# A change to a kernel

A Trainium2 kernel in raw Bass. Each change is traced through the code before it is run; then its result is given, and at the end why.

## The inputs

From the reference program:

~~~python
D_MODEL = 1024
BATCH = 1
SEQ = 512
DEPTH = 2
DEC_BATCH = 8
DEC_SEQ = 8
PAST_LEN = 4096
PAGE_SIZE = 128
N_META = 16
N_MIXERS = 2
SC_WIDTH = 3
CF_WIDTH = 31
D_SC = D_MODEL
D_CF = D_MODEL
N_GROUPS = 4
EXPERTS_PER_GROUP = 8
N_EXPERTS = N_GROUPS * EXPERTS_PER_GROUP
TOP_K = 2
D_EXPERT = D_MODEL // 4
ALPHA = float((2 * DEPTH) ** 0.25)
BETA = float((8 * DEPTH) ** -0.25)
N_A = (DEPTH + 1) // 2
N_B = DEPTH // 2
LN_EPS = 1e-5
kernel_name = "hybrid_shortconv_conformer_hmoe_step"
_drawn_inputs = setup_inputs
def setup_inputs(seed: int = 0) -> dict:
    key = jax.random.key(seed)
    ks = jax.random.split(key, 32)
    f32 = jnp.float32
    nrm = lambda k, shape, s: jax.random.normal(k, shape, f32) * s
    d, F = D_MODEL, D_EXPERT
    return {
        "x_prompt": nrm(ks[0], (BATCH, SEQ, d), 1.0),
        "x_sample": nrm(ks[1], (DEC_BATCH, DEC_SEQ, d), 1.0),
        "state_conv_a": nrm(ks[2], (N_A, DEC_BATCH, SC_WIDTH - 1, D_SC), 1.0),
        "state_conv_b": nrm(ks[3], (N_B, DEC_BATCH, CF_WIDTH - 1, D_CF), 1.0),
        "meta_tokens": nrm(ks[4], (N_META, d), 1.0),
        "sc_w_in": nrm(ks[5], (N_A, d, 3 * D_SC), d ** -0.5),
        "sc_conv_w": nrm(ks[6], (N_A, SC_WIDTH, D_SC), SC_WIDTH ** -0.5),
        "sc_w_out": nrm(ks[7], (N_A, D_SC, d), BETA * D_SC ** -0.5),
        "cf_w_pw1": nrm(ks[8], (N_B, d, 2 * D_CF), d ** -0.5),
        "cf_b_pw1": nrm(ks[9], (N_B, 2 * D_CF), 0.02),
        "cf_conv_w": nrm(ks[10], (N_B, CF_WIDTH, D_CF), CF_WIDTH ** -0.5),
        "cf_conv_b": nrm(ks[11], (N_B, D_CF), 0.02),
        "cf_ln_g": 1.0 + nrm(ks[12], (N_B, D_CF), 0.02),
        "cf_ln_b": nrm(ks[13], (N_B, D_CF), 0.02),
        "cf_w_pw2": nrm(ks[14], (N_B, D_CF, d), BETA * D_CF ** -0.5),
        "cf_b_pw2": nrm(ks[15], (N_B, d), 0.02),
        "ln1_g": 1.0 + nrm(ks[16], (DEPTH, d), 0.02),
        "ln1_b": nrm(ks[17], (DEPTH, d), 0.02),
        "ln2_g": 1.0 + nrm(ks[18], (DEPTH, d), 0.02),
        "ln2_b": nrm(ks[19], (DEPTH, d), 0.02),
        "rt_group_w": nrm(ks[20], (DEPTH, d, N_GROUPS), d ** -0.5),
        "rt_group_b": nrm(ks[21], (DEPTH, N_GROUPS), 0.01),
        "rt_expert_w": nrm(ks[22], (DEPTH, d, N_EXPERTS), d ** -0.5),
        "rt_expert_b": nrm(ks[23], (DEPTH, N_EXPERTS), 0.01),
        "moe_w_gate": nrm(ks[24], (DEPTH, N_EXPERTS, d, F), d ** -0.5),
        "moe_w_up": nrm(ks[25], (DEPTH, N_EXPERTS, d, F), d ** -0.5),
        "moe_w_down": nrm(ks[26], (DEPTH, N_EXPERTS, F, d), BETA * F ** -0.5),
    }
def setup_inputs(seed=0):
    import zlib
    import numpy as np
    out = dict(_drawn_inputs(seed))
    spreads = {}
    factors = {'cf_conv_b': 5.497,
     'cf_ln_g': 17.641,
     'cf_ln_b': 37.373,
     'cf_b_pw2': 16.217,
     'rt_group_b': 114.414,
     'rt_expert_b': 6.693}
    for name, (base, spread) in spreads.items():
        noise = np.random.default_rng([zlib.crc32(name.encode()), seed]).standard_normal(out[name].shape)
        drawn = base * np.exp(spread * noise) if base else spread * noise
        out[name] = __import__('jax').numpy.asarray(drawn.astype(out[name].dtype))
    for name, factor in factors.items():
        out[name] = (out[name] * factor).astype(out[name].dtype)
    return out
~~~

## The kernel

This version passes the check below. Parts that the changes do not touch are left out, as marked.

~~~python
from contextlib import ExitStack
import concourse.bass as bass
from concourse import mybir
ALU = mybir.AluOpType
ACT = mybir.ActivationFunctionType
F32 = mybir.dt.float32
F32R = mybir.dt.float32r
I32 = mybir.dt.int32
U32 = mybir.dt.uint32
BF16 = mybir.dt.bfloat16
AX = mybir.AxisListType.X
P = 128
# ... lines 13 to 15 left out
def build_decoder_step(nc, x_prompt, x_sample, state_a, state_b, meta, sc_w_in, sc_conv_w, sc_w_out,
# ... lines 17 to 19 left out
    _, SEQ, D = x_prompt.shape
    NS, DS, _ = x_sample.shape
    META = meta.shape[0]
    DEPTH, E, _, F = w_gate.shape
    G = rg_w.shape[2]
    EG = E // G
    KA, KB = sc_conv_w.shape[1], cf_conv_w.shape[1]
    HA, HB = KA - 1, KB - 1
    NP = META + SEQ
    T = NP + NS * DS
    NT = -(-T // P)
    ROWS = [min(P, T - t * P) for t in range(NT)]
    C = D // P
# ... lines 33 to 42 left out
    R = P // 2
# ... lines 44 to 60 left out
    with ExitStack() as ctx:
        def sb(name, shape, dt=F32):
            return ctx.enter_context(nc.sbuf_tensor(name, shape, dt))
        def sem(name):
            return ctx.enter_context(nc.semaphore(name))
        ps = ctx.enter_context(nc.psum_tensor("ps", [P, 8, BANK], F32))
        B_TURN, B_RANK, B_LOGIT = 6, 4, 5
# ... lines 68 to 75 stand in the diff
        assert C * T + DIAGS * P + C * SB >= SLOT
        at = SHARED * SLOT
# ... lines 78 to 83 left out
        KC = C // 2
# ... lines 85 to 92 left out
        w_hi = rounded("w_hi", [P, 2, KC, P], 2 * C * T)
        w_lo = rounded("w_lo", [P, 2, KC, P], 2 * C * T + 2 * KC * P)
        work = arena[:, ARENA - WORK:ARENA]
# ... lines 96 to 102 stand in the diff
        ones16 = sb("ones16", [P, P], BF16)
        before16 = sb("before16", [P, P], BF16)
        pick16 = sb("pick16", [P, NT, E], BF16)
        ident = sb("ident", [P, P])
        keep_h = sb("keep_h", [P, P])
        ones = sb("ones", [P, P])
        eps = sb("eps", [P, 1])
# ... lines 110 to 115 stand in the diff
        r_goh = sb("r_goh", [P, NT, G])
        pick = sb("pick", [P, 2, NT, E])
        gates = sb("gates", [P, 2, NT])
# ... lines 119 to 140 left out
        mv = sb("mv", [P, NT, 2])
        sd = sb("sd", [P, NT, 2])
# ... lines 143 to 149 left out
        at = C * T
# ... lines 151 to 175 left out
        xT = work[:, D:2 * D].rearrange("p (k n) -> p k n", n=P)
# ... lines 177 to 180 left out
        at = 0
# ... lines 182 to 193 left out
        at = C * T
        gate_y = [[arena[:, at + (2 * t + c) * P:at + (1 + 2 * t + c) * P] for c in range(2)] for t in range(NT)]
        assert C * T + 2 * NT * P <= 2 * NCH * UNIT
# ... lines 197 to 202 stand in the diff
        r_over = work[:, 1536:1536 + E * CAP].rearrange("p (e i) -> p e i", i=CAP)
# ... lines 204 to 214 left out
        x_dram = nc.dram_tensor("x_rows_dram", (T, D), F32).ap()
        y_dram = nc.dram_tensor("y_rows_dram", (PAIRS, D), F32).ap()
        def sc_tap(k, j): return cvec[:, k * C + j:k * C + j + 1]
        def bias_a(j): return cvec[:, KA * C + j:KA * C + j + 1]
        def bias_g(j): return cvec[:, KA * C + C + j:KA * C + C + j + 1]
# ... lines 220 to 231 stand in the diff
        x_stored = sem("x_stored")
# ... lines 233 to 236 left out
        rows_act = sem("rows_act")
# ... lines 238 to 243 left out
        mixer_slots_used = sem("mixer_slots_used")
        h_turned = sem("h_turned")
        hT_act, hT_dve = sem("hT_act"), sem("hT_dve")
# ... lines 247 to 256 left out
        state_turned, state_act, state_out = sem("state_turned"), sem("state_act"), sem("state_out")
        proj_done, z_done = sem("proj_done"), sem("z_done")
# ... lines 259 to 261 left out
        ln_gained, ln_done = sem("ln_gained"), sem("ln_done")
        logits_done, logits_read = sem("logits_done"), sem("logits_read")
        exp_in, exp_out = sem("exp_in"), sem("exp_out")
# ... lines 265 to 267 left out
        step_s = sem("dve_step")
        pool_step = sem("pool_step")
        L = range(DEPTH)
# ... lines 271 to 286 left out
        NWIN, NWOUT = C // WIN_BLOCKS, 2
# ... lines 288 to 328 left out
        def record(engine, s, first=0, n=2):
# ... lines 330 to 335 left out
        def _(sp):
# ... lines 337 to 341 left out
            def mixer_pieces(layer, i):
                n = SEQ_MIX[layer] + i
                s = slot(n)
                if layer == 0 and i < NWIN:
                    w = WIN_BLOCKS * P
                    v = s[:, 0:C * 3 * w].rearrange("p (k g c) -> p k g c", k=C, g=3)
                    src = sc_w_in[0].rearrange("(p k) (g c) -> p k g c", k=C, g=3)
                    return [(v[:, :, to, :], src[:, :, g, i * w:(i + 1) * w]) for to, g in ((0, 1), (1, 2), (2, 0))]
                if layer == 1 and i < NPW:
                    nb = min(PW_BLOCKS, C - i * PW_BLOCKS)
                    v = s[:, 0:C * 2 * nb * P].rearrange("p (k g c) -> p k g c", k=C, g=2)
                    src = cf_w1[0].rearrange("(p k) (g c) -> p k g c", k=C, g=2)
                    c0 = i * PW_BLOCKS * P
                    return [(v[:, :, to, :], src[:, :, g, c0:c0 + nb * P]) for to, g in ((0, 1), (1, 0))]
                half = i - (NWIN if layer == 0 else NPW)
# ... lines 357 to 359 left out
            def load_expert(layer, r, number=None):
# ... lines 361 to 369 left out
                for dst, src in ((s[:, 0:u], w_gate[layer, e1].rearrange("e (p k) f -> p (e k f)", k=C)),
                                 (s[:, u:2 * u], w_up[layer, e1].rearrange("e (p k) f -> p (e k f)", k=C)),
                                 (s[:, 2 * u:3 * u], w_down[layer, e1].rearrange("e (p k) d -> p (e k d)", k=FK))):
                    sp.dma_start(dst, src, **cond).then_inc(slot_loaded[r % SLOTS], 16)
            def wait_copied(layer, upto):
                duos = (upto + 1) // 2
                sp.wait_ge(gu_ready[layer], NCH * duos + 1)
                sp.wait_ge(dn_ready[layer], FK * duos + 1)
            def pass_on(n):
                sp.wait_ge(slot_loaded[place(n)], given[place(n)])
# ... lines 380 to 387 stand in the diff
                sp.dma_start(lnp[:, 0, :], ln1_g[0].partition_broadcast(P)).then_inc(lnp_loaded, 16)
                sp.dma_start(lnp[:, 1, :], ln1_b[0].partition_broadcast(P)).then_inc(lnp_loaded, 16)
            for layer in L:
                if layer > 0:
                    sp.wait_ge(tab_ready, layer)
                for i in range(MIX_SLOTS[layer] + SLOTS):
# ... lines 394 to 397 left out
                    if place(n) == SHARED:
                        sp.wait_ge(mixer_slots_used, sum(MIX_SLOTS[:layer + 1]))
                    if m is not None and place(n) != SHARED:
# ... lines 401 to 404 left out
                        else:
                            used = sum(MIX_SLOTS[:layer]) + m - SEQ_MIX[layer] + 1
                            sp.wait_ge(mixer_slots_used, used)
                    if n == 1:
                        for t in range(NT):
                            sp.wait_ge(h_loaded[t], 16 if 0 < t < NT - 1 else 32)
# ... lines 411 to 418 left out
                sp.wait_ge(tab_ready, layer + 1)
                base = list(given)
                with sp.Fori(1, E // SLOTS) as g:
                    for r in range(SLOTS):
                        behind = (r - LAG) % SLOTS
                        sofar = g * 48 - 48 + base[behind] if r < LAG else g * 48 + base[behind]
                        sp.wait_ge(slot_loaded[behind], sofar)
                        sp.sem_inc(weights_ready, 1)
# ... lines 427 to 434 left out
            for t in range(NT):
                sp.wait_ge(ln_done, NT * (2 * DEPTH - 1) + t + 1)
# ... lines 437 to 439 left out
                sp.dma_start(y_prompt[0, r0:r0 + hi - lo, :], h[lo:hi, t, :]).then_inc(out_stored, 16)
                if t == NT - 1:
                    sp.dma_start(y_sample.rearrange("s t d -> (s t) d"), h[META:ROWS[t], t, :]).then_inc(out_stored, 16)
            sp.wait_ge(out_stored, 16 * (NT + 1))
        @block.scalar
        def _(act):
# ... lines 446 to 452 left out
            def load_ln_params(i):
                gp, bp = ((ln1_g, ln1_b), (ln2_g, ln2_b))[i % 2]
                act.dma_start(lnp[:, 0, :], gp[i // 2].partition_broadcast(P)).then_inc(lnp_loaded, 16)
                act.dma_start(lnp[:, 1, :], bp[i // 2].partition_broadcast(P)).then_inc(lnp_loaded, 16)
# ... lines 457 to 467 stand in the diff
                last.then_inc(hT_act, 1)
            def split_hi(p):
                act.wait_ge(weights_ready, p.n + 1)
                for c in range(2):
# ... lines 472 to 474 left out
                    nc.scalar.copy(w_hi[:, i % 2], raw_chunk(p, c)).then_inc(w_hi_ready, 1)
            def scale_h(t, signal):
                nc.scalar.mul(h[0:ROWS[t], t, :], h[0:ROWS[t], t, :], ALPHA).then_inc(signal, 1)
            def deviation(m):
                t, n = m % NT, ROWS[m % NT]
                act.wait_ge(var_ready, m + 1)
                nc.scalar.activation(sd[0:n, t, 0:1], mv[0:n, t, 1:2], ACT.Sqrt, bias=eps[0:n, 0:1]).then_inc(sd_ready, 1)
# ... lines 482 to 489 left out
            def experts(l):
                act.wait_ge(tab_ready, l + 1)
                last = last_duo(act)
                def copy_xT(s):
                    act.wait_ge(x_turned[l], s + 1)
                    nc.scalar.copy(xT_e.rearrange("p (b k) n -> p b (k n)", b=2),
                                   ps[:, B_TURN:B_TURN + 2, :]).then_inc(xT_ready[l], 1)
# ... lines 497 to 527 left out
            for p in PRODUCTS[0]:
                split_hi(p)
                if p.index == 1:
                    act.wait_ge(rows_turned, 1)
                    nc.scalar.copy(cvec[:], ps[:, B_ROWS, 0:NV + KB * C])
                    nc.scalar.copy(hist_a[:].rearrange("p c n -> p (c n)"),
                                   ps[:, B_ROWS + 1, 0:C * NS * HA]).then_inc(rows_act, 1)
# ... lines 535 to 543 left out
                nc.scalar.copy(c_sb[j % 2].rearrange("p (a n) -> p a n", a=2),
                               ps[:, pair:pair + 2, 0:HALF]).then_inc(c_copied, 1)
            state_rows(0, SA)
            act.dma_start(new_a_prompt[0, 0], stage[0:HA, :]).then_inc(state_out, 16)
# ... lines 548 to 578 stand in the diff
                act.wait_ge(ln_done, (i + 2) * NT)
                load_ln_params(i + 2)
# ... lines 581 to 598 left out
                def keep_state(j, new):
                    u = glu_of[j]
                    nc.scalar.copy(keep[:, j, 0:HB], u[:, NP:WB])
                    nc.scalar.copy(keep[:, j, HB:SB].rearrange("p (s r) -> p s r", r=DS), new).then_inc(keep_b, 1)
# ... lines 603 to 661 left out
                act.dma_start(new_b_sample[0, :, HB - DS:HB, :], stage[HB:SB, :]).then_inc(state_out, 16)
# ... lines 663 to 667 left out
            act.wait_ge(state_out, 16 * 5)
        @block.gpsimd
        def _(pool):
            done = [0]
            def step(ins):
                done[0] += 1
                ins.then_inc(pool_step, 1)
                pool.wait_ge(pool_step, done[0])
# ... lines 676 to 692 left out
            for v in (sc_conv_w[0].rearrange("k (j c) -> (k j) c", c=P),
# ... lines 694 to 700 stand in the diff
            taps = cf_conv_w[0].rearrange("k (j c) -> (k j) c", c=P)
            for i in range(2):
                pool.dma_start(cfrows[i], taps[i * KBR:(i + 1) * KBR, :]).then_inc(rows_loaded, 16)
            pool.dma_start(harows, state_a[0].rearrange("s r d -> (s r) d")).then_inc(rows_loaded, 16)
            step(nc.gpsimd.iota(ids[:].bitcast(I32), pattern=[[1, 2], [2 * P, NT]], base=1, channel_multiplier=2))
            step(nc.gpsimd.tensor_copy(ids[:], ids[:].bitcast(I32)))
            for c in range(2):
                nc.gpsimd.tensor_tensor(ids[:, c], ids[:, c], valid[:], ALU.mult).then_inc(iota_made, 1)
            def split_lo(p):
# ... lines 710 to 714 left out
                if p.frees:
                    pool.wait_ge(w_lo_ready, i + 1)
                    pool.sem_inc(mixer_slots_used, 1)
            def experts(l):
# ... lines 719 to 731 left out
                pool.wait_ge(x_stored, 16 * NT * (l + 1))
# ... lines 733 to 738 left out
                with pool.Fori(0, last - 1) as s:
                    pool.wait_ge(x_turned[l], s + 2)
                    load_x(s + 2)
# ... lines 742 to 747 stand in the diff
                                                ALU.mult).then_inc(gates_laid, 1)
                store_y(last)
            pool.wait_ge(consts_made, 1)
            nc.gpsimd.tensor_scalar(keep_h[:], ident[:], ALPHA, None, ALU.mult).then_inc(alpha_laid, 1)
            for layer in L:
                if layer == 1:
                    pool.wait_ge(b2_loaded, 16)
                    for t in range(NT):
                        n = ROWS[t]
                        pool.wait_ge(h_mul, t + 1)
                        nc.gpsimd.tensor_tensor(h[0:n, t, :], h[0:n, t, :], stage[0:n, :], ALU.add).then_inc(h_scaled, 1)
# ... lines 759 to 763 left out
        def _(pe):
            pe.wait_ge(consts_made, 3)
            pe.wait_ge(zeros_made, 1)
            def turn_h(m):
                t, n = m % NT, ROWS[m % NT]
# ... lines 769 to 775 stand in the diff
                last.then_inc(h_turned, 1)
            def product_T(p, pair, done):
# ... lines 778 to 793 left out
                pe.sem_inc(w_used, 1)
            def product_plain(p, pair, done):
# ... lines 796 to 801 left out
                last.then_inc(done, 1)
# ... lines 803 to 847 stand in the diff
                    pe.wait_ge(ln_gained, NT * (2 * layer + 1) + t - 2)
                for half in range(2):
                    nc.tensor.matmul(ps[0:n, bank + half, :], keep_h[0:n, 0:n], h[0:n, t, half * DH:(half + 1) * DH],
                                     start=True, stop=False)
            def combine(layer, t):
                n, bank = ROWS[t], z_bank(t)
# ... lines 854 to 861 left out
            def combine_all(layer):
# ... lines 863 to 867 left out
                for t in range(NT):
                    if t >= 3:
                        alpha_h(layer, t)
# ... lines 871 to 880 stand in the diff
                    for u in range(t + 1):
# ... lines 882 to 888 left out
                pe.wait_ge(z_done, 2 * NT * (layer + 1))
# ... lines 890 to 899 left out
            def experts(l):
# ... lines 901 to 909 left out
                def gate_up(s, first):
# ... lines 911 to 913 left out
                    for c in range(NCH):
                        pe.wait_ge(gu_ready[l], NCH * s + (c + 2))
                        for i in range(2):
                            k = 2 * c + i
                            for x in range(2):
                                own = slice(x * R, (x + 1) * R)
# ... lines 920 to 923 left out
                def down(s, first):
# ... lines 925 to 927 left out
                    for k in range(FK):
                        pe.wait_ge(dn_ready[l], FK * s + (k + 2))
                        for half in range(2):
                            for x in range(2):
                                own = slice(x * R, (x + 1) * R)
# ... lines 933 to 942 left out
                pe.wait_ge(z_done, 2 * NT * (l + 1))
                pe.sem_inc(dn_used[l], 1)
# ... lines 945 to 957 left out
            for t in range(NT):
                pe.wait_ge(h_loaded[t], 16 if 0 < t < NT - 1 else 32)
                turn_h(t)
# ... lines 961 to 967 stand in the diff
                for j in range(C):
                    n = NS * HA
                    last = nc.tensor.transpose(ps[:, B_ROWS + 1, j * n:(j + 1) * n], harows[:, j * P:(j + 1) * P], ident[0:n, 0:n])
                last.then_inc(rows_turned, 1)
            for p in PRODUCTS[0]:
# ... lines 973 to 975 left out
                if p.index == 3:
                    pe.wait_ge(rows_act, 1)
# ... lines 978 to 981 left out
            for j in range(C):
                last = nc.tensor.transpose(ps[0:SA, 4 + j // 4, (j % 4) * P:(j % 4 + 1) * P], keep[:, j, 0:SA], ident[:])
            last.then_inc(state_turned, 1)
            pe.wait_ge(a_mixed, C)
            mixer_tail(0)
# ... lines 987 to 993 stand in the diff
                    pe.wait_ge(hist_read, i)
                for j in range(C):
                    last = nc.tensor.transpose(ps[:, 6 + j // 4, (j % 4) * NHB:(j % 4 + 1) * NHB],
                                               hb_rows[:, j * P:(j + 1) * P], ident[0:NHB, 0:NHB])
                last.then_inc(hist_turned, 1)
            def conv_taps(k0, k1):
# ... lines 1000 to 1013 left out
                if k1 == KB:
                    pe.wait_ge(diag_used, KB)
                    pe.sem_inc(pe_conv_done, 1)
# ... lines 1017 to 1057 left out
        def _(dve):
            done = [0]
            def step(ins):
                done[0] += 1
                ins.then_inc(step_s, 1)
                dve.wait_ge(step_s, done[0])
            nc.vector.memset(ones[:], 1.0)
            nc.vector.memset(ones16[:], 1.0)
            nc.vector.memset(eps[:], LN_EPS)
            nc.vector.memset(logit[:], 0.0)
            nc.vector.memset(scan[:], 0.0)
            nc.vector.memset(tab[:], 0)
# ... lines 1070 to 1080 stand in the diff
                    at = (slice(None), slice(i * KC, (i + 1) * KC), slice(t * P, t * P + n))
                    last = nc.vector.tensor_tensor(hT_lo[at], src, hT_hi[at].bitcast(F32), ALU.subtract)
                last.then_inc(hT_dve, 1)
            def aggregate(m):
                t, n = m % NT, ROWS[m % NT]
                nc.vector.bn_aggr(mv[0:n, t, :], bn[0:n, t].rearrange("p a b -> p (a b)")).then_inc(var_ready, 1)
            def ln_stats(m, halves):
                t, n = m % NT, ROWS[m % NT]
                for i in range(2):
# ... lines 1090 to 1117 stand in the diff
                    for half in range(2):
                        i = 2 * NT * layer + 2 * t + half
                        dve.wait_ge(proj_done, i + 1)
                        x = h[0:n, t, half * DH:(half + 1) * DH]
                        nc.vector.tensor_tensor(x, ps[0:n, 2 * (t % 2) + half, :], x, ALU.add).then_inc(z_done, 1)
# ... lines 1123 to 1135 stand in the diff
            def cut_ids():
                dve.wait_ge(iota_made, 9)
# ... lines 1138 to 1143 left out
            def route(layer):
                dve.wait_ge(logits_read, NT * (layer + 1))
# ... lines 1146 to 1148 left out
                gmax, gi, gsum, gp, m1, i1, m2, i2, dm, ex, den, w1 = small[0:12]
# ... lines 1150 to 1152 left out
                tt = nc.vector.tensor_tensor
                step(nc.vector.tensor_reduce(gmax, gl, AX, ALU.max))
                tt(r_g[:, 0], gl, over(gmax, G), ALU.subtract).then_inc(exp_in, 1)
# ... lines 1156 to 1164 left out
                for src, m, i, oh in ((sel, m1, i1, oh0), (sel2, m2, i2, oh1)):
# ... lines 1166 to 1170 left out
                    if src is sel:
                        step(nc.vector.scalar_tensor_tensor(out=sel2, in0=oh, scalar=-3.0e38, in1=sel,
                                                            op0=ALU.mult, op1=ALU.add))
                tt(dm, m2, m1, ALU.subtract).then_inc(exp_in, 1)
                step(tt(r_goh[:], r_goh[:], over(valid[:], G), ALU.mult))
                for c, oh in ((0, oh0), (1, oh1)):
                    ins = tt(pick[:, c].rearrange("p t (g e) -> p t g e", g=G),
                             r_goh[:].unsqueeze(3).to_broadcast([P, NT, G, EG]),
# ... lines 1179 to 1191 stand in the diff
                nc.vector.memset(cnt[:, 2, 0:EARLY], 1.0)
                nc.vector.tensor_scalar(cnt[:, 2, EARLY:E], cnt[:, 0, EARLY:E], 0.0, None, ALU.is_gt)
                step(tt(r_over, cnt[:, 0, :].unsqueeze(2).to_broadcast([P, E, CAP]),
                        steps[:].unsqueeze(1).to_broadcast([P, E, CAP]), ALU.is_gt))
                step(nc.vector.tensor_reduce(cnt[:, 1, :], r_over, AX, ALU.add))
                step(nc.vector.tensor_copy(scan[:, 0, :, H:], cnt[:, 1:3]))
                src, by = 0, 1
                while by < E:
                    step(tt(scan[:, 1 - src, :, H:], scan[:, src, :, H:], scan[:, src, :, H - by:H + E - by], ALU.add))
                    src, by = 1 - src, 2 * by
# ... lines 1202 to 1219 left out
                tt(r_low[:], iota_n[:].unsqueeze(1).to_broadcast([P, 2 * NT, P]),
                   poshf[:, 0].unsqueeze(2).to_broadcast([P, 2 * NT, P]), ALU.is_equal).then_inc(places_ready, 1)
# ... lines 1222 to 1243 left out
                step(nc.vector.tensor_reduce(duos, begun, AX, ALU.add))
                for i in range(2):
                    nc.vector.tensor_scalar(tab[:, T_LAST + i:T_LAST + i + 1], duos, float(i + 1), None, ALU.subtract)
                dve.wait_ge(cols_turned, layer + 1)
# ... lines 1248 to 1253 stand in the diff
                def copy_gu(s, ranks, first):
# ... lines 1255 to 1265 left out
                def multiply(s, first):
# ... lines 1267 to 1269 left out
                    nc.vector.tensor_tensor(hid, silu_sb, ps[:, B_GU, F:2 * F], ALU.mult).then_inc(hid_done[l], 1)
# ... lines 1271 to 1273 left out
                dve.sem_inc(gu_ready[l], 1)
# ... lines 1275 to 1288 left out
            def combine(layer):
                for t in range(NT):
                    m = NT * (2 * layer + 1) + t
                    dve.wait_ge(combined, NT * layer + t + 1)
                    halves = ps[0:ROWS[t], z_bank(t):z_bank(t) + 2, :]
# ... lines 1294 to 1297 left out
            dve.wait_ge(rows_act, 1)
            for i in range(2):
                step(nc.vector.memset(u_in[i][:, 0:HA], 0.0))
            for j in range(C):
# ... lines 1302 to 1323 left out
                nc.vector.tensor_tensor(m[:, 0:HALF], ps[:, pair, 0:HALF], acc_a[:, 0:HALF], ALU.mult)
                nc.vector.tensor_tensor(m[:, HALF:NP], ps[:, pair + 1, 0:PH], acc_a[:, HALF:NP], ALU.mult)
                sampled = work[:, 2 * LA + 2 * T + WA:2 * LA + 2 * T + LA]
                ins = nc.vector.tensor_tensor(seqs(m[:, NP:T], DS), seqs(ps[:, pair + 1, PH:HALF], DS),
# ... lines 1328 to 1333 stand in the diff
            combine(0)
# ... lines 1335 to 1339 left out
            def gate(j):
# ... lines 1341 to 1350 left out
                for out, in0, in1 in (
                        (u[:, HB:HB + HALF], ps[:, pair, 0:HALF], sg[:, 0:HALF]),
                        (u[:, HB + HALF:WB], ps[:, pair + 1, 0:PH], sg[:, HALF:NP]),
                        (new, seqs(ps[:, pair + 1, PH:HALF], DS), seqs(sg[:, NP:T], DS))):
# ... lines 1355 to 1360 stand in the diff
                sums = (seqs(mixT[:, j, :], DS), seqs(odd_taps, DS))
                dve.wait_ge(spread, DVE_CONVS.index(j) + 1)
                for k in range(KB):
# ... lines 1364 to 1366 left out
                    out, src = sums[k % 2], v[:, :, k:k + DS]
# ... lines 1368 to 1379 left out
                nc.vector.tensor_tensor(mixT[:, j, :], mixT[:, j, :], odd_taps, ALU.add).then_inc(conv_step, 1)
                taken += 1
                dve.wait_ge(conv_step, taken)
                dve.sem_inc(conv_done, 1)
            dve.wait_ge(pe_conv_read, 1)
            dve.wait_ge(sums_done, 1)
            for a, own in enumerate(halves_of):
                nc.vector.tensor_scalar(mean_sb[:, own], ps[:, B_SUM + a, 0:HALF], 1.0 / D, None, ALU.mult).then_inc(centred, 1)
            dve.wait_ge(vars_done, 1)
            for a, own in enumerate(halves_of):
                dve.wait_ge(mean_squared, a + 1)
                nc.vector.scalar_tensor_tensor(out=rstd_sb[:, own], in0=ps[:, B_VAR + a, 0:HALF], scalar=1.0 / D,
                                               in1=odd_taps[:, own], op0=ALU.mult, op1=ALU.subtract).then_inc(centred, 1)
# ... lines 1393 to 1430 left out
~~~

## The check

Each version is built for the chip and then run in the instruction-level simulator with its race detector on. The run must end, and the outputs must be finite and agree with the reference within bounds. A version can fail by a data race, a semaphore race, a deadlock, NaN or inf, wrong values, a read of memory that it has not written, or a refusal by the build. The simulator fills memory that was never written with NaN and refuses most reads of bytes that still belong to an earlier tile.

## Change 1, to the kernel above

~~~diff
--- before.py
+++ after.py
@@ -68,8 +68,6 @@
         B_GU, B_HIDT, B_Y = 0, 1, 2
         def turn_bank(m):
             return B_TURN - 2 * (m % 4) if m < NT else B_TURN
-        def turned_by_dve(m):
-            return m if m <= 2 * NT else max(2 * NT, m - NT)
         B_ROWS = 6
         DIAGS = 8
         ring = sb("ring", [P, SHARED * SLOT + C * T + DIAGS * P + C * SB])
@@ -96,7 +94,7 @@
         stage = sb("stage", [P, D])
         lnp = sb("lnp", [P, 2, D])
         hist_a = sb("hist_a", [P, C, NS * HA])
-        NV = KA * C + 2 * C + 3 * C
+        NV = KA * C + 2 * C + 3 * C + 2 * DEPTH * C
         cvec = sb("cvec", [P, NV + KB * C])
         rw = sb("rw", [P, DEPTH, C, G + E])
         rb = sb("rb", [P, DEPTH, G + E])
@@ -110,6 +108,7 @@
         iota_p = sb("iota_p", [P, 2])
         iota_m = sb("iota_m", [P, EG])
         valid = sb("valid", [P, NT])
+        fold = sb("fold", [P, DEPTH, 2, G + E])
         logit = sb("logit", [P, NT, G + E])
         r_small = sb("r_small", [P, 24, NT])
         r_g = sb("r_g", [P, 3, NT, G])
@@ -197,6 +196,7 @@
         def z_bank(t):
             return (4, 0, 2)[t % 3]
         assert len(picked) == NT and C * T + DIAGS * P + C * SB >= 6 * D
+        rb_k = pick[:].rearrange("p c t e -> p (c t e)")[:, 0:C * (G + E)].rearrange("p (k g) -> p k g", k=C)
         r_e = work[:, 0:6 * NT * EG].rearrange("p (i t e) -> p i t e", t=NT, e=EG)
         r_pick = work[:, 512:512 + NT * E].rearrange("p (t e) -> p t e", e=E)
         r_pos = work[:, 1024:1024 + 2 * NT * E].rearrange("p (i t e) -> p i t e", t=NT, e=E)
@@ -220,12 +220,16 @@
         def conv_b(j): return cvec[:, KA * C + 2 * C + j:KA * C + 2 * C + j + 1]
         def cln_g(j): return cvec[:, KA * C + 3 * C + j:KA * C + 3 * C + j + 1]
         def cln_b(j): return cvec[:, KA * C + 4 * C + j:KA * C + 4 * C + j + 1]
+        def ln1_col(l, i): return cvec[:, KA * C + (5 + 2 * l + i) * C:KA * C + (6 + 2 * l + i) * C]
         def cf_tap(k, j): return cvec[:, NV + k * C + j:NV + k * C + j + 1]
         h_turn = h[:].rearrange("p t (q k) -> p t k q", k=C)
         def seqs(ap, width):
             return ap.rearrange("p (s w) -> p s w", w=width)
         h_loaded = [sem(f"h_loaded{t}") for t in range(NT)]
         rows_loaded = sem("rows_loaded")
+        gates_made = sem("gates_made")
+        fold_in, fold_done, fold_read = sem("fold_in"), sem("fold_done"), sem("fold_read")
+        z_turned, zT_ready = sem("z_turned"), sem("zT_ready")
         router_loaded = sem("router_loaded")
         lnp_loaded = sem("lnp_loaded")
         b2_loaded = sem("b2_loaded")
@@ -380,8 +384,8 @@
                 sp.sem_inc(weights_ready, 1)
             def load_router():
                 for l in L:
-                    sp.dma_start(rw[:, l, :, 0:G], rg_w[l].rearrange("(p k) g -> p k g", k=C)).then_inc(router_loaded, 16)
-                    sp.dma_start(rw[:, l, :, G:G + E], re_w[l].rearrange("(p k) e -> p k e", k=C)).then_inc(router_loaded, 16)
+                    sp.dma_start(rw[:, l, :, 0:G], rg_w[l].rearrange("(k p) g -> p k g", k=C)).then_inc(router_loaded, 16)
+                    sp.dma_start(rw[:, l, :, G:G + E], re_w[l].rearrange("(k p) e -> p k e", k=C)).then_inc(router_loaded, 16)
                     sp.dma_start(rb[:, l, 0:G], rg_b[l].partition_broadcast(P)).then_inc(router_loaded, 16)
                     sp.dma_start(rb[:, l, G:G + E], re_b[l].partition_broadcast(P)).then_inc(router_loaded, 16)
                 sp.dma_start(new_b_sample[0, :, 0:HB - DS, :], state_b[0, :, DS:HB, :]).then_inc(state_out, 16)
@@ -457,11 +461,9 @@
             def copy_hT(m):
                 t, n = m % NT, ROWS[m % NT]
                 act.wait_ge(h_turned, m + 1)
-                for i in range(1 if m // NT % 2 else 2):
+                for i in range(2):
                     src = ps[:, turn_bank(m) + i, :].rearrange("p (k n) -> p k n", n=P)[:, :, 0:n]
-                    if m // NT % 2:
-                        last = nc.scalar.copy(xT[:, 0:KC, 0:n], src)
-                    elif m >= NT:
+                    if m >= NT:
                         last = nc.scalar.copy(hT[:, i * KC:(i + 1) * KC, t * P:t * P + n], src)
                     else:
                         last = nc.scalar.copy(hT_hi[:, i * KC:(i + 1) * KC, t * P:t * P + n], src)
@@ -548,31 +550,39 @@
             act.dma_start(new_a_sample[0].rearrange("s r d -> (s r) d"), stage[HA:SA, :]).then_inc(state_out, 16)
             for layer in L:
                 i = 2 * layer
-                for t in range(NT + 1):
+                def copy_zT(t, half):
+                    n = ROWS[t]
+                    act.wait_ge(z_turned, 2 * NT * layer + 2 * t + half + 1)
+                    src = ps[:, B_TURN + half, :].rearrange("p (k n) -> p k n", n=P)[:, :, 0:n]
+                    nc.scalar.copy(xT[:, half * KC:(half + 1) * KC, 0:n], src).then_inc(zT_ready, 1)
+                def store_x(t):
+                    n = ROWS[t]
+                    act.wait_ge(ln_done, i * NT + t + 1)
+                    act.dma_start(x_dram[t * P:t * P + n, :], h[0:n, t, :]).then_inc(x_stored, 16)
+                for t in range(NT):
                     if t >= 1:
-                        act.wait_ge(ln_done, i * NT + t)
-                        n = ROWS[t - 1]
-                        act.dma_start(x_dram[(t - 1) * P:(t - 1) * P + n, :], h[0:n, t - 1, :]).then_inc(x_stored, 16)
-                        copy_hT((i + 1) * NT + t - 1)
-                    if t < NT:
-                        deviation(i * NT + t)
-                act.wait_ge(ln_done, (i + 1) * NT)
-                load_ln_params(i + 1)
-                if layer == 0:
-                    act.wait_ge(state_out, 16 * 3)
-                    act.dma_start(stage[:], cf_b2[0].partition_broadcast(P)).then_inc(b2_loaded, 16)
+                        copy_zT(t - 1, 1)
+                        store_x(t - 1)
+                    copy_zT(t, 0)
+                    deviation(i * NT + t)
+                copy_zT(NT - 1, 1)
                 for r in range(2):
                     act.wait_ge(exp_in, 2 * layer + r + 1)
                     if r == 0:
                         nc.scalar.activation(r_g[:, 2], r_g[:, 0], ACT.Exp).then_inc(exp_out, 1)
                     else:
                         nc.scalar.activation(r_small[:, 9], r_small[:, 8], ACT.Exp).then_inc(exp_out, 1)
+                store_x(NT - 1)
+                load_ln_params(i + 1)
+                if layer == 0:
+                    act.wait_ge(state_out, 16 * 3)
+                    act.dma_start(stage[:], cf_b2[0].partition_broadcast(P)).then_inc(b2_loaded, 16)
                 experts(layer)
                 for t in range(NT + 1):
                     if t < NT:
                         deviation((i + 1) * NT + t)
                     if layer == 0 and t >= 1:
-                        copy_hT((i + 2) * NT + t - 1)
+                        copy_hT(NT + t - 1)
                         scale_h(t - 1, h_mul)
                 if layer == DEPTH - 1:
                     continue
@@ -694,7 +704,8 @@
                       cf_b1[0:1].rearrange("o (j c) -> (o j) c", c=P),
                       cf_conv_b[0:1].rearrange("o (j c) -> (o j) c", c=P),
                       cf_ln_g[0:1].rearrange("o (j c) -> (o j) c", c=P),
-                      cf_ln_b[0:1].rearrange("o (j c) -> (o j) c", c=P)):
+                      cf_ln_b[0:1].rearrange("o (j c) -> (o j) c", c=P),
+                      *(v[l:l + 1].rearrange("o (j c) -> (o j) c", c=P) for l in L for v in (ln1_g, ln1_b))):
                 n = v.shape[0]
                 pool.dma_start(vrows[at:at + n, :], v).then_inc(rows_loaded, 16)
                 at += n
@@ -742,6 +753,7 @@
                     store_y(s)
                 store_y(last - 1)
                 pool.wait_ge(products_over, l + 1)
+                pool.wait_ge(gates_made, l + 1)
                 for t in range(NT):
                     for c in range(2):
                         nc.gpsimd.tensor_scalar(gate_y[t][c], ident[:], gates[:, c, t:t + 1], None,
@@ -769,7 +781,7 @@
                 before = m - 3 if m < NT else m
                 if before >= 1:
                     pe.wait_ge(hT_act, before)
-                    pe.wait_ge(hT_dve, turned_by_dve(before))
+                    pe.wait_ge(hT_dve, min(before, NT))
                 for k in range(C):
                     last = nc.tensor.transpose(ps[:, turn_bank(m) + k // 4, (k % 4) * P:(k % 4) * P + n],
                                                h_turn[0:n, t, k, :], ident[0:n, 0:n])
@@ -803,45 +815,62 @@
                 if p.frees:
                     pe.wait_ge(done, p.index + 1)
                     pe.sem_inc(mixer_slots_used, 1)
-            def project(layer, t, half):
+            def project(layer, t, half, js):
                 n = ROWS[t]
                 n0 = SEQ_MIX[layer] + MIX_SLOTS[layer] - 2
                 w = slot(n0 + half)[:, 0:C * DH].rearrange("p (j n) -> p j n", j=C)
                 pe.wait_ge(weights_ready, n0 + half + 1)
                 if layer == 1:
                     pe.wait_ge(b_mixed, C if t * P + n <= HALF else 2 * C)
-                for j in range(C):
+                for j in js:
                     last = nc.tensor.matmul(ps[0:n, 2 * (t % 2) + half, :], mixT[:, j, t * P:t * P + n],
                                             w[:, j, :], start=(j == 0), stop=(j == C - 1))
-                last.then_inc(proj_done, 1)
-            def route(layer, t):
+                if j == C - 1:
+                    last.then_inc(proj_done, 1)
+            def turn_z(layer, t, half):
                 n = ROWS[t]
-                m = NT * (2 * layer + 1) + t
-                pe.wait_ge(hT_act, m + 1)
-                pe.wait_ge(hT_dve, turned_by_dve(m + 1))
+                pe.wait_ge(z_done, 2 * NT * layer + 2 * t + half + 1)
+                if half == 0 and t == 0:
+                    pe.wait_ge(fold_read, layer + 1)
+                if t >= 1:
+                    pe.wait_ge(zT_ready, 2 * NT * layer + 2 * (t - 1) + half + 1)
+                for k in range(KC):
+                    at = (half * KC + k) * P
+                    last = nc.tensor.transpose(ps[:, B_TURN + half, k * P:k * P + n], h[0:n, t, at:at + P], ident[0:n, 0:n])
+                last.then_inc(z_turned, 1)
+            def route(layer, t, half):
+                n = ROWS[t]
+                pe.wait_ge(zT_ready, 2 * NT * layer + 2 * t + half + 1)
                 w = G + E
-                for k in range(C):
+                for k in range(half * KC, (half + 1) * KC):
                     last = nc.tensor.matmul(ps[0:n, B_LOGIT, t * w:(t + 1) * w], xT[:, k, 0:n],
                                             rw[:, layer, k, :], start=(k == 0), stop=(k == C - 1))
-                last.then_inc(logits_done, 1)
+                if half == 1:
+                    last.then_inc(logits_done, 1)
+            def fold_norm(layer):
+                pe.wait_ge(fold_in, layer + 1)
+                nc.tensor.matmul(ps[:, B_TURN, 0:C * (G + E)], ones[:], rb_k.rearrange("p k g -> p (k g)"), start=True, stop=True)
+                nc.tensor.matmul(ps[:, B_TURN + 1, 0:C * (G + E)], ones[:], rw[:, layer].rearrange("p k g -> p (k g)"),
+                                 start=True, stop=True).then_inc(fold_done, 1)
             def mixer_tail(layer):
-                def turn(t):
-                    pe.wait_ge(ln_done, NT * 2 * layer + t + 1)
-                    turn_h(NT * (2 * layer + 1) + t)
+                fold_norm(layer)
                 for t in range(NT):
                     if t >= 2:
                         pe.wait_ge(z_done, 2 * NT * layer + 2 * (t - 1))
-                    project(layer, t, 0)
+                    project(layer, t, 0, range(C))
                     if t >= 1:
-                        turn(t - 1)
-                    project(layer, t, 1)
-                    if t == NT - 1:
-                        pe.wait_ge(proj_done, 2 * NT * (layer + 1))
-                        pe.sem_inc(mixer_slots_used, 2)
+                        turn_z(layer, t - 1, 1)
+                    project(layer, t, 1, range(KC))
                     if t >= 1:
-                        route(layer, t - 1)
-                turn(NT - 1)
-                route(layer, NT - 1)
+                        route(layer, t - 1, 0)
+                        route(layer, t - 1, 1)
+                    turn_z(layer, t, 0)
+                    project(layer, t, 1, range(KC, C))
+                pe.wait_ge(proj_done, 2 * NT * (layer + 1))
+                pe.sem_inc(mixer_slots_used, 2)
+                route(layer, NT - 1, 0)
+                turn_z(layer, NT - 1, 1)
+                route(layer, NT - 1, 1)
             def alpha_h(layer, t):
                 n, bank = ROWS[t], z_bank(t)
                 if t >= 3:
@@ -871,10 +900,10 @@
                     combine(layer, t)
                     if layer == 0 and t >= 1:
                         pe.wait_ge(ln_done, NT + t)
-                        turn_h(2 * NT + t - 1)
+                        turn_h(NT + t - 1)
                 if layer == 0:
                     pe.wait_ge(ln_done, NT + NT)
-                    turn_h(3 * NT - 1)
+                    turn_h(2 * NT - 1)
             def rank(layer):
                 pe.wait_ge(picks_ready, layer + 1)
                 for t in range(NT):
@@ -961,7 +990,7 @@
             pe.wait_ge(hT_act, NT)
             pe.wait_ge(hT_dve, NT)
             def turn_rows():
-                pe.wait_ge(rows_loaded, 16 * 8)
+                pe.wait_ge(rows_loaded, 16 * (8 + 2 * DEPTH))
                 nc.tensor.transpose(ps[:, B_ROWS, 0:NV], vrows, ident[0:NV, 0:NV])
                 for i in range(2):
                     nc.tensor.transpose(ps[:, B_ROWS, NV + i * KBR:NV + (i + 1) * KBR], cfrows[i], ident[0:KBR, 0:KBR])
@@ -987,7 +1016,7 @@
             rank(0)
             experts(0)
             combine_all(0)
-            pe.wait_ge(hT_act, 3 * NT)
+            pe.wait_ge(hT_act, 2 * NT)
             def turn_history(i):
                 pe.wait_ge(hist_loaded, 16 * (i + 1))
                 if i:
@@ -1070,11 +1099,6 @@
             nc.vector.memset(stage[:], 0.0).then_inc(zeros_made, 1)
             def copy_hT(m):
                 t, n = m % NT, ROWS[m % NT]
-                if m // NT % 2:
-                    dve.wait_ge(h_turned, m + 1)
-                    src = ps[:, B_TURN + 1, :].rearrange("p (k n) -> p k n", n=P)[:, :, 0:n]
-                    nc.vector.tensor_copy(xT[:, KC:C, 0:n], src).then_inc(hT_dve, 1)
-                    return
                 dve.wait_ge(hT_act, m + 1)
                 for i in range(2):
                     src = ps[:, turn_bank(m) + i, :].rearrange("p (k n) -> p k n", n=P)[:, :, 0:n]
@@ -1090,28 +1114,55 @@
                     ins = nc.vector.bn_stats(bn[0:n, t, i, :], halves[:, i, :])
                 step(ins)
                 aggregate(m)
-            def ln_apply(m, halves):
+            def ln_gain(m, halves):
                 t, n = m % NT, ROWS[m % NT]
                 x = h[0:n, t, :].rearrange("p (a c) -> p a c", a=2)
-                gain, shift = [lnp[0:n, i, :].rearrange("p (a c) -> p a c", a=2) for i in range(2)]
+                gain = lnp[0:n, 0, :].rearrange("p (a c) -> p a c", a=2)
                 dve.wait_ge(var_ready, m + 1)
                 dve.wait_ge(lnp_loaded, 32 * (m // NT + 1))
                 nc.vector.scalar_tensor_tensor(out=x, in0=halves, scalar=mv[0:n, t, 0:1], in1=gain,
                                                op0=ALU.subtract, op1=ALU.mult).then_inc(ln_gained, 1)
+            def ln_rstd(m):
+                t, n = m % NT, ROWS[m % NT]
                 dve.wait_ge(sd_ready, m + 1)
                 step(nc.vector.reciprocal(sd[0:n, t, 1:2], sd[0:n, t, 0:1]))
+            def ln_shift(m):
+                t, n = m % NT, ROWS[m % NT]
+                x = h[0:n, t, :].rearrange("p (a c) -> p a c", a=2)
+                shift = lnp[0:n, 1, :].rearrange("p (a c) -> p a c", a=2)
                 dve.wait_ge(ln_gained, m + 1)
                 nc.vector.scalar_tensor_tensor(out=x, in0=x, scalar=sd[0:n, t, 1:2], in1=shift,
                                                op0=ALU.mult, op1=ALU.add).then_inc(ln_done, 1)
+            def ln_apply(m, halves):
+                ln_gain(m, halves)
+                ln_rstd(m)
+                ln_shift(m)
             def read_logits(layer, t):
                 n, w = ROWS[t], G + E
+                own = logit[0:n, t, :]
                 dve.wait_ge(logits_done, NT * layer + t + 1)
+                step(nc.vector.scalar_tensor_tensor(out=own, in0=fold[0:n, layer, 1, :], scalar=mv[0:n, t, 0:1],
+                                                    in1=ps[0:n, B_LOGIT, t * w:(t + 1) * w], op0=ALU.mult, op1=ALU.add))
+                nc.vector.scalar_tensor_tensor(out=own, in0=own, scalar=sd[0:n, t, 1:2], in1=fold[0:n, layer, 0, :],
+                                               op0=ALU.mult, op1=ALU.add).then_inc(logits_read, 1)
+            def lay_fold(layer):
                 dve.wait_ge(router_loaded, 16 * 4 * DEPTH)
-                nc.vector.tensor_tensor(logit[0:n, t, :], ps[0:n, B_LOGIT, t * w:(t + 1) * w],
-                                        rb[0:n, layer, :], ALU.add).then_inc(logits_read, 1)
+                dve.wait_ge(rows_act, 1)
+                gain, shift = [ln1_col(layer, i).unsqueeze(2).to_broadcast([P, C, G + E]) for i in range(2)]
+                step(nc.vector.tensor_tensor(rb_k, rw[:, layer], shift, ALU.mult))
+                nc.vector.tensor_tensor(rw[:, layer], rw[:, layer], gain, ALU.mult).then_inc(fold_in, 1)
+            def read_fold(layer):
+                dve.wait_ge(fold_done, layer + 1)
+                for i in range(2):
+                    src = ps[:, B_TURN + i, 0:C * (G + E)].rearrange("p (k g) -> p g k", k=C)
+                    step(nc.vector.tensor_reduce(fold[:, layer, i, :], src, AX, ALU.add))
+                nc.vector.tensor_scalar(fold[:, layer, 1, :], fold[:, layer, 1, :], -1.0, None, ALU.mult)
+                nc.vector.tensor_tensor(fold[:, layer, 0, :], fold[:, layer, 0, :], rb[:, layer, :], ALU.add).then_inc(fold_read, 1)
+                dve.wait_ge(fold_read, layer + 1)
             def mixer_tail(layer):
-                def turned(t):
-                    copy_hT(NT * (2 * layer + 1) + t)
+                def rows(t):
+                    return h[0:ROWS[t], t, :].rearrange("p (a c) -> p a c", a=2)
+                read_fold(layer)
                 for t in range(NT):
                     m, n = NT * 2 * layer + t, ROWS[t]
                     dve.wait_ge(h_scaled, NT * layer + t + 1)
@@ -1123,13 +1174,15 @@
                         dve.wait_ge(z_done, i + 1)
                         ins = nc.vector.bn_stats(bn[0:n, t, half, :], x)
                         if half == 0 and t >= 1:
-                            turned(t - 1)
+                            dve.wait_ge(z_turned, 2 * NT * layer + 2 * t)
+                            ln_gain(m - 1, rows(t - 1))
+                            ln_shift(m - 1)
+                            read_logits(layer, t - 1)
                     step(ins)
                     aggregate(m)
-                    ln_apply(m, h[0:n, t, :].rearrange("p (a c) -> p a c", a=2))
-                    if t >= 1:
-                        read_logits(layer, t - 1)
-                turned(NT - 1)
+                    ln_rstd(m)
+                dve.wait_ge(z_turned, 2 * NT * (layer + 1))
+                ln_gain(m, rows(NT - 1))
                 read_logits(layer, NT - 1)
             def over(ap, n):
                 return ap.unsqueeze(2).to_broadcast([P, NT, n])
@@ -1179,13 +1232,7 @@
                              oh.unsqueeze(2).to_broadcast([P, NT, G, EG]), ALU.mult)
                 step(ins)
                 tt(pick16[:], pick[:, 0], pick[:, 1], ALU.add).then_inc(picks_ready, 1)
-                dve.wait_ge(exp_out, 2 * layer + 2)
-                step(nc.vector.tensor_reduce(gsum, r_g[:, 2], AX, ALU.add))
-                step(nc.vector.reciprocal(gp, gsum))
-                step(nc.vector.tensor_scalar(den, ex, 1.0, None, ALU.add))
-                step(nc.vector.reciprocal(w1, den))
-                step(tt(gates[:, 0, :], gp, w1, ALU.mult))
-                step(tt(gates[:, 1, :], gates[:, 0, :], ex, ALU.mult))
+                ln_shift(NT * (2 * layer + 1) - 1)
                 dve.wait_ge(ranked, layer + 1)
                 H = E // 2
                 step(nc.vector.tensor_copy(cnt[:, 0, :], ps[:, B_RANK, NT * E:(NT + 1) * E]))
@@ -1248,6 +1295,13 @@
                 nc.vector.tensor_scalar(tab[:, 0:TAB], ps[0:1, B_LOGIT, 0:TAB], -1.0, None, ALU.add)
                 dve.wait_ge(ids_ready, layer + 1)
                 nc.vector.tensor_copy(tab[:, T_EXPERT:T_LAST], ps[0:1, B_LOGIT, TAB:COLS * TAB]).then_inc(tab_ready, 1)
+                dve.wait_ge(exp_out, 2 * layer + 2)
+                step(nc.vector.tensor_reduce(gsum, r_g[:, 2], AX, ALU.add))
+                step(nc.vector.reciprocal(gp, gsum))
+                step(nc.vector.tensor_scalar(den, ex, 1.0, None, ALU.add))
+                step(nc.vector.reciprocal(w1, den))
+                step(tt(gates[:, 0, :], gp, w1, ALU.mult))
+                tt(gates[:, 1, :], gates[:, 0, :], ex, ALU.mult).then_inc(gates_made, 1)
             def experts(l):
                 dve.wait_ge(tab_ready, l + 1)
                 last = last_duo(dve)
@@ -1328,6 +1382,7 @@
                                               seqs(sampled, HA + DS)[:, :, 0:DS], ALU.mult)
                 ins.then_inc(a_mixed, 1)
             cut_ids()
+            lay_fold(0)
             mixer_tail(0)
             route(0)
             experts(0)
@@ -1355,6 +1410,7 @@
                     ins = nc.vector.scalar_tensor_tensor(out=out, in0=in0, scalar=bias_a(j), in1=in1,
                                                          op0=ALU.add, op1=ALU.mult)
                 ins.then_inc(glu_done, 1)
+            lay_fold(1)
             gate(0)
             for j in DVE_CONVS:
                 v = window_of[j]
~~~

### Trace

1. Hunks in order.
 - `turned_by_dve` is removed.
 - `NV` grows by `2 * DEPTH * C`.
 - `fold`, the view `rb_k` (over `pick`), `ln1_col` and seven semaphores are added.
 - Router rows load as `(k p)`.
 - ACT's `copy_hT` loses its form for odd `m // NT`; `copy_zT` replaces it, and `store_x` replaces the inline store to `x_dram`.
 - Pool loads four more vector rows and waits `gates_made`.
 - PE gets split `project`, `turn_z`, split `route`, `fold_norm` and a new `mixer_tail`.
 - Turn numbers drop from 2·NT+t to NT+t.
 - DVE gets split `ln_apply`, fused `read_logits`, `lay_fold` and `read_fold`. The gate arithmetic moves behind `tab_ready`, and the last `ln_shift` moves into `route`.

2. Sizes. T = 16+512+64 = 592, NT = 5, rows 128×4 and 80, C = 8, G+E = 36. NV = 24+16+24+32 = 96 rows, within 128. NV + KB·C = 96+248 = 344 fp32, within one 512-column bank. `rb_k` needs 288 of `pick`'s 320 columns. The fold matmuls write 288 columns each. `fold` adds 576 bytes per partition, a small growth. All fit.

3. Do the column numbers agree? Rows before the new ones: 24, 16, 8, 8, 8 = KA·C+5C, where `ln1_col(0,0)` starts. Load order is l outer, gain then shift, as in `(5 + 2 * l + i)`. Partition c of column k is feature 128k+c. `turn_z` takes columns `(half * KC + k) * P` onward, and rw is `(k p)`. They agree. The wait `16 * (8 + 2 * DEPTH)` is 12 DMAs: 5+4 rows, 2 taps, 1 history.

4. Algebra. Logit = rstd·(z·gW − mean·ΣgW) + ΣbW + rb. Bank 6 holds the sums of `rb_k` (shift·W), bank 7 those of gained W. `fold[.,1]` is negated and `fold[.,0]` gets rb. `read_logits` forms exactly this. The first operation is a `step`, so the second reads finished data. It has only one PSUM tensor input, which is legal.

5. Could `lay_fold(0)` deadlock on `router_loaded`? The place of `load_router()` is unseen. The old `mixer_tail` and `route` of PE, printed whole, read rw with no wait on that load, so a wait that orders it must stand ahead of the tail. A load held back by the tail itself would then not have worked before either. `rows_act` comes in products of layer 0. No cycle shows.

6. Counts outside the tail. DVE `copy_hT` now runs only m = 0..4, so `min(before, NT)` is reachable. Turns for layer 1 are m = 5..9: `turn_h(5)` waits hT_act 5, ACT `copy_hT(5)` waits h_turned 6, and PE then waits hT_act 10. These match.

7. Tail, t = 0. PE: `fold_norm`, `project(0,0)`, half of `project(0,1)`. `turn_z(0,0)` waits z_done 1 and fold_read 1, then the rest gives proj_done 2. ACT `copy_zT(0,0)` waits z_turned 1, then `deviation(0)`. DVE gets sd_ready. t = 1: DVE adds half 0 (z_done 3) and waits z_turned 2, which PE supplies after `project(1,0)`. Then come ln_gain, ln_shift and `read_logits(0)`, which waits logits_done 1. PE's `route(0,0/1)` waits zT_ready 1 and 2, and ACT supplies 2 before `store_x(0)`. No cycle. The split group in bank 2·(t%2)+1 is interrupted only by writes to banks 5, 6 and 7, so its written bits survive.

8. Reuse of xT and banks 6/7. `turn_z(1,0)` waits zT_ready 1, so bank 6 has been read. `copy_zT(1,0)` waits z_turned 3, issued behind `route(0,*)`. TensorE matmuls complete in program order, so the old xT has been read. Closed by `act.wait_ge(z_turned, ...)`.

9. Is DVE's read of bank 5 ordered against PE's next logits in bank 5? Each tile's logits lie at `ps[0:n, B_LOGIT, t * w:(t + 1) * w]`, all in one bank. Middle trip: `route(2,0)` runs in PE's t = 3 trip after `turn_z(2,1)`, which waits z_done 6. DVE increments that in half 1 of t = 2, after `read_logits(1)` in half 0. Ordered.

10. The last trip differs. After the loop PE issues `route(layer, NT - 1, 0)` before `turn_z(layer, NT - 1, 1)`, so z_done 10 has not been awaited. What PE has awaited:
 - z_done 9 in `turn_z(4,0)`: DVE's half 0 add of tile 4, ahead of `read_logits(3)`;
 - proj_done 10: PE's own;
 - zT_ready 9: ACT `copy_zT(4,0)`, which follows `store_x(3)`, whose `ln_done` 4 comes from `ln_shift(3)`, again ahead of `read_logits(3)`.
 
 DVE's order is `ln_gain(m - 1)`, `ln_shift(m - 1)`, `read_logits(layer, t - 1)`. Nothing that PE waits on follows the last of these. DVE reads bank 5 columns 108–143 on 128 partitions; PE writes columns 144–179 on 80 partitions. Same bank, same quadrants, disjoint columns.

11. Does disjointness save it? The PSUM page of the Trainium skill states that two engines on one bank and quadrant collide even at disjoint columns, and that ordering must be by bank. The old text had this order: route(4) waited for DVE's `turned(4)`, issued after `read_logits(3)`. The removed `hT_dve` wait carried it. By timing, DVE probably reads first while ACT still copies, but no semaphore says so.

12. Layer 1: `fold_norm(1)` writes banks 6 and 7 once fold_in reaches 2, which `lay_fold(1)` gives before `gate(0)`. It precedes the `b_mixed` wait inside `project`. B_SUM, B_VAR and the PE lines in front are left out, so this stays open as a second possible conflict.

13. Remaining places. `ln_shift(4)` in `route` follows both exp_in increments, so ACT's exps do not block `store_x(4)`. `load_ln_params` follows ln_done of every tile. Pool waits `gates_made` before reading gates. xT's columns are reused by `r_pos` only after logits_done 5. `rb_k` is read before `pick` is rewritten, by `fold_done`. All close.

14. Weighing: arithmetic, counts and progress hold. The printed fault is step 10's bank 5 access in the last tile, first met in layer 0: DVE reads and PE writes one bank with no ordering chain. Its doubt is whether the detector judges by ordering and bank or by actual overlap. The forecast is a data race of the bank-conflict kind.

Verdict before the run: it fails with a data race (chance of passing: 38 in 100).

### Result

The version failed with a data race.

~~~text
PsumBankConflict: PSUM bank conflict (core 0): PE WRITE(ps) and the earlier DVE READ(ps) both use PSUM bank 5, partitions 0-31, and nothing orders them: the earlier instruction is DVE instruction #166 and engine PE is only synchronized with DVE instructions through #165.
Prior Instruction I-5562 : DVE TensorScalarPtr wait:S[logits_done]>=4 out=[dt.float32@logit_set+108:[[180, 128], [1, 36]]] in=[dt.float32@fold_set+36:[[144, 128], [1, 36]], dt.float32@mv_set+6:[[10, 128], [1, 1]], dt.float32@ps_set+2668:[[4096, 128], [1, 36]]] op0=AluOpType.mult reverse0=False op1=AluOpType.add reverse1=False apply_transpose=False is_tensor_scalar_addr=False is_scalar_tensor_tensor=True is_tensor_tensor_scan=False negate_second_output=False  update:S[dve_step]++1
Current Instruction I-3870 :  PE Matmult wait:S[zT_ready]>=9 out=[dt.float32@ps_set+2704:[[4096, 80], [1, 36]]] in=[dt.float32@rw_set:[[576, 128], [1, 36]], dt.float32@arena_set+12544:[[16160, 128], [1, 80]]] start_tensor_calc=True stop_tensor_calc=False tile_size=(128, 128) tile_position=(0, 0) 
~~~

## Trying a fix

Step 10 found this fault. The message's DVE read at `ps_set+2668` is `read_logits(0, 3)` with `logits_done` at 4; the PE write at `ps_set+2704`, behind `zT_ready` 9, is `route(0, 4, 0)`. The repair must order them: `logits_read` 4 does. Step 12's open bank conflict likely needs `b_mixed` before `fold_norm(1)`.

~~~diff
--- before.py
+++ after.py
@@ -850,4 +850,6 @@
             def fold_norm(layer):
                 pe.wait_ge(fold_in, layer + 1)
+                if layer == 1:
+                    pe.wait_ge(b_mixed, C)
                 nc.tensor.matmul(ps[:, B_TURN, 0:C * (G + E)], ones[:], rb_k.rearrange("p k g -> p (k g)"), start=True, stop=True)
                 nc.tensor.matmul(ps[:, B_TURN + 1, 0:C * (G + E)], ones[:], rw[:, layer].rearrange("p k g -> p (k g)"),
@@ -869,4 +871,5 @@
                 pe.wait_ge(proj_done, 2 * NT * (layer + 1))
                 pe.sem_inc(mixer_slots_used, 2)
+                pe.wait_ge(logits_read, NT * (layer + 1) - 1)
                 route(layer, NT - 1, 0)
                 turn_z(layer, NT - 1, 1)
~~~

`logits_read` reaches 4, and 9 in layer 1, after DVE's read of bank 5, and that read needs only `logits_done` 4 or 9, which PE has issued by then, so no cycle arises. The fifth increment needs logits behind the wait, so it is ordered. The `b_mixed` wait stands just ahead of the same wait in `project`. The main risk is a second conflict in layer 1 or left-out lines that the first stop hid. Chance of passing: 70 in 100.

The patched version passed the check.

The run confirms the patch as a whole, in the simulator; it was not run on a chip. The `logits_read` wait cures the fault. The `b_mixed` wait, a guess at left-out lines, was not tested alone; it may add order without need and gives up layer 1's freedom to run `fold_norm` before `b_mixed`. The forecast's "needs only `logits_done` 4 or 9" is false: the read also stands behind `z_turned` 8 or 18.

## Why change 1 failed

The PSUM page of the Trainium skill gives the deciding rule: order two engines by bank and quadrant, even for disjoint columns. Before the change, PE's `hT_dve` wait in `route` kept it, since DVE issued the last `turned(NT - 1)` behind the previous tile's `read_logits`. A chip is exposed too: an overlap raises `PSUM_COLLISION` and can corrupt the read. Intervening work makes an overlap improbable (not run).

The trace in hindsight. The forecast of a data race was right. Step 10 decided it, and step 11 named the removed `hT_dve` protection correctly.

Three details are false. Step 1: "seven semaphores"; the hunk adds six: `gates_made`, `fold_in`, `fold_done`, `fold_read`, `z_turned`, `zT_ready`. Step 1 again: "four more vector rows"; Pool issues four more DMAs of C = 8 rows each, the 32 rows by which `NV` grows. Step 7: the split group is interrupted only by writes to banks 5 and 6 (`route`, then `turn_z(layer, t, 0)`); the write to bank 7 in `turn_z(layer, t - 1, 1)` comes before the group opens. Nothing rested on any of them.

Step 5 leaned on the unseen place of `load_router()`. Its "must stand ahead of the tail" was too strong: `project` waits on `weights_ready` inside the old tail, ahead of `route`, and that wait could have carried the order. The patched version keeps that and passed, which settles it for the simulator only. Step 12's conflict in banks 6 and 7 stays undecided: the patched version waits for `b_mixed` ahead of `fold_norm(1)`, so its pass does not show whether the order was missing. The doubt in step 14 about the detector is settled: it judges by bank and ordering.

To carry over. When a change replaces a handshake that also ordered PSUM accesses, trace the epilogue separately: for each TensorE write, find the wait or chain of waits that proves the other engine's last access to that bank and those quadrants complete, even when columns are disjoint.
